# A change to a kernel

A Trainium2 kernel in raw Bass. Each change is traced through the code before it is run; then its result is given, and at the end why.

## The inputs

From the reference program:

~~~python
D_MODEL = 1024
BATCH = 1
SEQ = 1024
DEPTH = 1
ATT_HEADS = 8
ATT_KV_HEADS = 2
ATT_HEAD_DIM = 64
ATT_WIDTH = ATT_HEADS * ATT_HEAD_DIM
WINDOW = 128
ATT_BLOCK = 128
N_BUCKETS = 32
MAX_DISTANCE = 128
ML_HEADS = 4
ML_DQK = 64
ML_DV = 128
ML_WIDTH = ML_HEADS * ML_DV
ML_CHUNK = 64
CONV_K = 4
D_MIX = ATT_WIDTH + ML_WIDTH
IN_SPLITS = [ATT_WIDTH, ATT_KV_HEADS * ATT_HEAD_DIM, ATT_KV_HEADS * ATT_HEAD_DIM,
             ML_HEADS * ML_DQK, ML_HEADS * ML_DQK, ML_WIDTH, ML_WIDTH, ML_HEADS, ML_HEADS]
N_IN = sum(IN_SPLITS)
SPLIT_POINTS = [int(v) for v in np.cumsum(IN_SPLITS)[:-1]]
N_GROUPS = 4
EXPERTS_PER_GROUP = 4
N_EXPERTS = N_GROUPS * EXPERTS_PER_GROUP
TOP_K = 2
D_FF_EXPERT = 512
EPS = 1e-6
kernel_name = "hymba_swa_mlstm_hier_moe"
_drawn_inputs = setup_inputs
def setup_inputs(seed: int = 0) -> dict:
    key = jax.random.key(seed)
    ks = jax.random.split(key, 20)
    f32 = jnp.float32
    nrm = lambda k, shape, s: jax.random.normal(k, shape, f32) * s
    gate_b = jnp.concatenate([
        nrm(ks[9], (DEPTH, ML_HEADS), 0.1),
        jnp.linspace(3.0, 6.0, ML_HEADS, dtype=f32)[None, :] + nrm(ks[10], (DEPTH, ML_HEADS), 0.1)], axis=-1)
    return {
        "x": nrm(ks[0], (BATCH, SEQ, D_MODEL), 1.0),
        "rel_bias": nrm(ks[1], (N_BUCKETS, ATT_HEADS), 0.5),
        "norm_mix_g": 1.0 + nrm(ks[2], (DEPTH, D_MODEL), 0.02),
        "w_in": nrm(ks[3], (DEPTH, D_MODEL, N_IN), D_MODEL ** -0.5),
        "q_norm_g": 1.0 + nrm(ks[4], (DEPTH, ATT_HEAD_DIM), 0.02),
        "k_norm_g": 1.0 + nrm(ks[5], (DEPTH, ATT_HEAD_DIM), 0.02),
        "attn_sink": nrm(ks[6], (DEPTH, ATT_HEADS), 0.5),
        "conv_w": nrm(ks[7], (DEPTH, CONV_K, 2 * ML_HEADS * ML_DQK), CONV_K ** -0.5),
        "conv_b": nrm(ks[8], (DEPTH, 2 * ML_HEADS * ML_DQK), 0.02),
        "gate_b": gate_b,
        "mlstm_norm_g": 1.0 + nrm(ks[11], (DEPTH, ML_WIDTH), 0.02),
        "w_out": nrm(ks[12], (DEPTH, D_MIX, D_MODEL), D_MIX ** -0.5),
        "norm_ffn_g": 1.0 + nrm(ks[13], (DEPTH, D_MODEL), 0.02),
        "w_router_group": nrm(ks[14], (DEPTH, D_MODEL, N_GROUPS), D_MODEL ** -0.5),
        "b_router_group": nrm(ks[15], (DEPTH, N_GROUPS), 0.01),
        "w_router_expert": nrm(ks[16], (DEPTH, D_MODEL, N_EXPERTS), D_MODEL ** -0.5),
        "b_router_expert": nrm(ks[17], (DEPTH, N_EXPERTS), 0.01),
        "w_gate": nrm(ks[18], (DEPTH, N_EXPERTS, D_MODEL, D_FF_EXPERT), D_MODEL ** -0.5),
        "w_up": nrm(jax.random.fold_in(ks[18], 1), (DEPTH, N_EXPERTS, D_MODEL, D_FF_EXPERT), D_MODEL ** -0.5),
        "w_down": nrm(ks[19], (DEPTH, N_EXPERTS, D_FF_EXPERT, D_MODEL), D_FF_EXPERT ** -0.5),
    }
def setup_inputs(seed=0):
    import zlib
    import numpy as np
    out = dict(_drawn_inputs(seed))
    spreads = {}
    factors = {'q_norm_g': 6.43,
     'k_norm_g': 6.996,
     'attn_sink': 64.0,
     'conv_b': 2.866,
     'mlstm_norm_g': 10.103,
     'b_router_group': 62.3,
     'b_router_expert': 14.593,
     'norm_ffn_g': 3.235}
    for name, (base, spread) in spreads.items():
        noise = np.random.default_rng([zlib.crc32(name.encode()), seed]).standard_normal(out[name].shape)
        drawn = base * np.exp(spread * noise) if base else spread * noise
        out[name] = __import__('jax').numpy.asarray(drawn.astype(out[name].dtype))
    for name, factor in factors.items():
        out[name] = (out[name] * factor).astype(out[name].dtype)
    return out
~~~

## The kernel

This version passes the check below. Parts that the changes do not touch are left out, as marked.

~~~python
import concourse.bass as bass
from concourse import mybir
from contextlib import ExitStack
def hymba_layer_program(nc, x, rel_bias, norm_mix_g, w_in, q_norm_g, k_norm_g, attn_sink, conv_w, conv_b,
                        gate_b, mlstm_norm_g, w_out, norm_ffn_g, w_router_group, b_router_group,
                        w_router_expert, b_router_expert, w_gate, w_up, w_down, bucket_onehot, out):
    F32 = mybir.dt.float32
    I32 = mybir.dt.int32
    U32 = mybir.dt.uint32
    F32R = mybir.dt.float32r
    ALU = mybir.AluOpType
    ACT = mybir.ActivationFunctionType
    AX = mybir.AxisListType.X
    P = 128
    S, D = x.shape[1], x.shape[2]
    TILES = S // P
    KC = D // P
# ... lines 18 to 20 left out
    AW = HEADS * HD
    KVW = KVH * HD
    MH = gate_b.shape[1] // 2
    CH = conv_w.shape[2]
    TAPS = conv_w.shape[1]
    CC = CH // P
# ... lines 27 to 30 left out
    PAIRS = MH // 2
    NG = w_router_group.shape[2]
    NE = w_router_expert.shape[2]
    EPG = NE // NG
    FF = w_gate.shape[3]
    FC = FF // P
    HALF = D // 2
    EPS = 1e-6
# ... lines 39 to 46 stand in the diff
    with ctx:
        def sb(name, shape, dt=F32):
            return ctx.enter_context(nc.sbuf_tensor(name, shape, dt))
        def pb(name):
            return ctx.enter_context(nc.psum_tensor(name, [P, 512], F32))
        def sems(names):
            return [ctx.enter_context(nc.semaphore(n)) for n in names.split()]
# ... lines 54 to 68 stand in the diff
        h2T = hnT
        wres = sb("w_res", [P, KC * NRES])
        wi = wres[:, :].rearrange("p (k n) -> p k n", k=KC)
# ... lines 72 to 75 left out
        osgT = sb1("osg", [P, FC, P])
        osg = osgT[:, :, :].rearrange("p a b -> p (a b)")
        qn = sb1("qn", [P, G, KVH, HD])
        kn = sb1("kn", [P, KVH, HD])
        gt = sb1("gt", [P, 64])
# ... lines 81 to 87 stand in the diff
        rpart = sb("rpart", [P, P])
        rsel = sb("rsel", [P, NG + NE])
# ... lines 90 to 109 left out
        warm = sb("warm", [1, 2])
# ... lines 111 to 131 left out
        qk = sb("qk", [P, CC, P])
# ... lines 133 to 140 left out
        darg = sb("darg", [P, MH, P])
# ... lines 142 to 147 left out
        hden, hd2, hrr, hsn = (sb(f"h_{n}", [P, MH]) for n in ("den", "den_sq", "scale", "num_sq"))
# ... lines 149 to 155 left out
        rl = sb("rl", [P, TILES, NG + NE])
        pay = sb("pay", [P, TILES, 2, 2], I32)
# ... lines 158 to 166 stand in the diff
        pieces_of = lambda b, n: [b[:, i * PW:(i + 1) * PW] for i in range(n)]
        slot = [*pieces_of(wres, 6), slot_b[:, 0:PW], junk, gffn[:, :], xin[:, 0, :], xin[:, 1, :], h2[:, :]]
        slot_in = [*pieces_of(bias[:, :, :].rearrange("p h k -> p (h k)"), 2), h2[:, :], junk] * 2 + [h2[:, :], junk] * 2
        slot_out = [*pieces_of(wres, 6), gmix[:, :], wres[:, 0:PW]]
        ints = sb("ints", [P, NI + TILES], I32)
        route_e = sb("route_e", [P, TILES * (NG + 1)])
        iota_f, iota_m = sb("iota_f", [P, NI]), sb("iota_m", [P, NG])
        off_e = sb("off_e", [P, TILES + 1, NE])
        Mall = sqk[:, 0:TILES * NE]
# ... lines 176 to 181 stand in the diff
         st_tab, st_zero) = sems("ld_xnorm ld_x0 ld_x1 ld_gain ld_gain_ffn ld_mix st_mix ld_wkvg ld_wconv ld_wrouter ld_consts ld_relbias "
                                 "ld_bias st_brow st_h st_ffn st_table st_zero")
        LDX = [ld_x0, ld_x1]
        (pool_const, pe_brow, dve_brow, pe_bias, dve_bias) = sems("pool_const pe_brow dve_brow pe_bias dve_bias")
        (pe_qkT, pe_hnT, pe_s0, pe_s1, pe_kvg, pe_g, pe_pT0, pe_pT1, pe_q, pe_pv0, pe_o, pe_cin, pe_st,
         pe_vm, pe_h, pe_u, pe_om, pe_mixT, pe_y0, pe_y1, pe_h2T, pe_r) = sems(
            "pe_qkT pe_hnT pe_s0 pe_s1 pe_kvg pe_g pe_pT0 pe_pT1 pe_q pe_pv0 pe_o pe_cin pe_st "
            "pe_vm pe_h pe_u pe_om pe_mixT pe_y0 pe_y1 pe_h2T pe_r")
        (act_v, act_qT, act_ssx, act_ln, act_hnT, act_p0, act_g, act_kvg, act_pT0, act_D, act_p1, act_q,
         act_pT1, act_cin, act_vm, act_mixT, act_qk, act_om, act_ssh, act_h2T, act_ssn) = sems(
            "act_v act_qT act_ssx act_ln act_hnT act_p0 act_g act_kvg act_pT0 act_D act_p1 act_q "
            "act_pT1 act_cin act_vm act_mixT act_qk act_om act_ssh act_h2T act_ssn")
        (dve_kg, dve_az, dve_hn, dve_nm0, dve_L0, dve_L1, dve_nm1, dve_ca, dve_hnT, dve_gT, dve_darg, dve_qg,
         dve_pT0, dve_pT1, dve_kw, dve_att, dve_sd, dve_qkn, dve_C, dve_mix, dve_mixT, dve_h,
         dve_h0, dve_hn2, dve_h2T, dve_rl, dve_cy, dve_sqk, dve_hss) = sems(
            "dve_kg dve_az dve_hn dve_nm0 dve_L0 dve_L1 dve_nm1 dve_ca dve_hnT dve_gT dve_darg dve_qg "
            "dve_pT0 dve_pT1 dve_kw dve_att dve_sd dve_qkn dve_C dve_mix dve_mixT dve_h "
            "dve_h0 dve_hn2 dve_h2T dve_rl dve_cy dve_sqk dve_hss")
        (pool_wr, pe_rp, act_rp) = sems("pool_router_pad pe_router_parts act_router_parts")
        (pool_rx, pool_rqk, pool_rhm, pool_rh, dve_const, dve_den) = sems("pool_rx pool_rqk pool_rhm pool_rh dve_const dve_den")
        (dve_chain, act_chain, pool_chain) = sems("dve_chain act_chain pool_chain")
        (dve_M, pe_pos, dve_pay, st_rows, dve_tab, dve_exps, act_exps) = sems(
            "dve_masks pe_positions dve_payload st_rows dve_tables dve_exponents act_exponentials")
# ... lines 205 to 213 stand in the diff
            return (j // RH) * G + r * RH + j % RH
        def round_heads(per_head, r):
            return per_head[:, :].rearrange("p (g r j) -> p g r j", g=KVH, r=G // RH)[:, :, r, :]
        def wait(eng, sem, value):
            if not (isinstance(value, int) and value <= 0):
                eng.wait_ge(sem, value)
        class Chain:
            def __init__(self, eng, sem):
                self.eng, self.sem, self.base, self.n, self.start = eng, sem, 0, 0, 0
# ... lines 223 to 225 left out
            def at(self, base):
                self.base, self.n = self.start + base, 0
            def __call__(self, ins):
                self.n += 1
                ins.then_inc(self.sem, 1)
                self.wait(self.sem, self.base + self.n)
        def tiles(eng, body, chain=None, per_tile=0):
            base = 0
            def one(t, u, main, nxt, ahead, at):
# ... lines 235 to 250 left out
        def tiles2(eng, body, chain=None, per_tile=0):
# ... lines 252 to 269 left out
        def _(sp):
# ... lines 271 to 284 left out
            for src, dst in ((q_norm_g[0, :].partition_broadcast(P), gq[:, :]),
# ... lines 286 to 294 left out
                with nc.allow_non_contiguous_dma("small constants"):
                    sp.dma_start(dst, src).then_inc(ld_c, 16)
            sp.wait_ge(dve_brow, 1)
            sp.dma_start(bias_rows, brow[:, :]).then_inc(st_brow, 16)
            sp.wait_ge(pool_const, 6)
            for dst in (out, ffn_in):
# ... lines 301 to 307 stand in the diff
            for i in range(4, 8):
# ... lines 309 to 312 left out
            sp.dma_start(bias[:, :, :], bass.AP(tensor=bias_rows.tensor, offset=0,
# ... lines 314 to 391 left out
            sp.wait_ge(pe_h2T, TILES)
# ... lines 393 to 399 stand in the diff
                    sp.wait_ge(*lo_ready(e - 1, i))
                    load_piece(e, i)
        @block.gpsimd
        def _(pool):
            chain = Chain(pool, pool_chain)
            chain(pool.memset(ident[:, :], 0.0))
            chain(pool.affine_select(out=ident[:, :], in_=ident[:, :], compare_op=ALU.not_equal, fill=1.0,
                                     base=0, pattern=[[-1, P]], channel_multiplier=1))
            chain(pool.memset(flip, 0.0))
            chain(pool.affine_select(out=flip, in_=flip, compare_op=ALU.not_equal, fill=1.0,
                                     base=1 - P, pattern=[[1, P]], channel_multiplier=1))
            chain(pool.memset(tri[:, :], 0.0))
            chain(pool.affine_select(out=tri[:, :], in_=tri[:, :], compare_op=ALU.is_ge, fill=NEG,
                                     base=0, pattern=[[1, P]], channel_multiplier=-1))
            pool.memset(mhalf[:, :], -0.5).then_inc(pool_const, 1)
            chain(pool.memset(rsel[:, :], 0.0))
            for q in range(4):
                chain(pool.affine_select(out=rsel[:, :], in_=rsel[:, :], compare_op=ALU.not_equal, fill=1.0,
                                         base=-q * WRC, pattern=[[-1, NG + NE]], channel_multiplier=1))
            pool.memset(wr[:, :, NG + NE:], 0.0).then_inc(pool_wr, 1)
            chain(pool.memset(selh[:, :, :], 0.0))
            chain(pool.affine_select(out=selh[:, :, :], in_=selh[:, :, :], compare_op=ALU.not_equal, fill=1.0,
                                     base=0, pattern=[[-1, MH], [0, P]], channel_multiplier=1))
            chain(pool.memset(selp[:, :, :], 0.0))
            sv = selp[:, :, :].rearrange("h c (a b) -> h c a b", a=2)
            chain(pool.affine_select(out=sv, in_=sv, compare_op=ALU.not_equal, fill=1.0, base=0,
                                     pattern=[[-2, PAIRS], [-1, 2], [0, P // 2]], channel_multiplier=1))
            pool.memset(warm[:, :], 0.0)
# ... lines 428 to 434 stand in the diff
            for e, n in ((eps_d, D), (eps_hd, HD), (eps_dv, DV)):
# ... lines 436 to 440 left out
            pool.memset(vm[:, :, DV:VE], 1.0).then_inc(pool_const, 1)
# ... lines 442 to 469 left out
            def body2(t, u, first, last):
                pool.wait_ge(act_ssh, t + 1)
                rsqrt(rsh[:, :], ssh[:, :], pool_rh, eps_d)
                if last:
                    pool.wait_ge(st_tab, 16)
# ... lines 475 to 478 left out
            def gather():
# ... lines 480 to 518 stand in the diff
                last = pool.value_load(tabi[0:1, LAST + e:LAST + e + 1] if isinstance(e, int) else
# ... lines 520 to 531 stand in the diff
        def _(act):
            chain = Chain(act, act_chain)
            def cp(dst, src):
                return act.activation(dst, src, ACT.Copy)
            def hn_high(t):
                act.wait_ge(act_hnT, t + 2)
                act.wait_ge(dve_hnT, t + 2)
                cp(mxh[:, :, :], hnT[:, :, :]).then_inc(act_hnh, 1)
            def in_high(i):
                act.wait_ge(ld_piece[i], 16)
                cp(whi[:, i * PW:(i + 1) * PW], slot_in[i]).then_inc(hi0, 1)
            def out_high(i):
                act.wait_ge(ld_piece[i], 32)
                act.wait_ge(pe_om, TILES)
                act.activation(whi[:, i * PW:(i + 1) * PW], slot_out[i], ACT.Copy,
                               scale=gml[:, i - AW // P:i - AW // P + 1] if i >= AW // P else 1.0).then_inc(hi0, 1)
# ... lines 548 to 554 stand in the diff
                               ACT.Exp).then_inc(act_exps, 1)
# ... lines 556 to 562 left out
            def body(t, u, main, nxt, ahead):
                v = 1 - u
                if nxt:
                    act.wait_ge(pe_hnT, t + 2)
                    wait(act, pe_om, t + 1)
                    cp(hnT[:, 0:4, :].rearrange("p a b -> p (a b)"), T0[:, :]).then_inc(act_hnT, 1)
# ... lines 569 to 680 left out
            sg = cy[:, :, :].rearrange("p a b -> p (a b)")
            HF = FF // 2
            def silu(t, half):
# ... lines 684 to 705 stand in the diff
                    sem, n = split_free(i)
                    act.wait_ge(sem, last * (FC + 1) + n + 1 if i < 2 * FC else last * FC + n)
                at = order(i) * PW
                cp(whi[:, at:at + PW], slot[i]).then_inc(act_hi, 1)
# ... lines 710 to 713 left out
            act.wait_ge(dve_tab, 1)
            rows_hi(0)
# ... lines 716 to 730 stand in the diff
                last = act.value_load(tabi[0:1, LAST + e:LAST + e + 1] if isinstance(e, int) else
# ... lines 732 to 738 stand in the diff
                def split(a, b):
                    for i in range(a, b):
                        split_hi(e + 1, i, last)
                tile(last, split)
            tile(inner_tiles(NE - 1), lambda a, b: None)
        @block.tensor
        def _(pe):
            def transposes(src, dst):
# ... lines 747 to 750 left out
                ins.then_inc(dst, 1)
            def three(out_, ah, al, bh, bl, start, stop):
                pe.matmul(out_, ah, bh, start=start, stop=False)
                pe.matmul(out_, ah, bl, start=False, stop=False)
                return pe.matmul(out_, al, bh, start=False, stop=stop)
# ... lines 756 to 981 left out
            pe.wait_ge(dve_tab, 1)
            HF = FF // 2
            gu_hi, lo_a = (w[:, 0:2 * FC * PW].rearrange("p (g k n) -> p g k n", g=2, k=KC)
                            for w in (whi, wlo))
            dn_hi, lo_b = (w[:, 2 * FC * PW:].rearrange("p (c n) -> p c n", c=FC)
                            for w in (whi, wlo))
            def rows_T(t):
                pe.wait_ge(ld_g, 16 * (t + 1))
                wait(pe, dve_mx, 2 * t)
                transposes(xg, pe_mx)
            def hidden_T(t, half):
                pe.wait_ge(dve_mh, 2 * t + half + 1)
                if half == 0:
                    wait(pe, dve_hT, 2 * t)
                for c in range(2):
# ... lines 997 to 1003 stand in the diff
                    cols = slice(half * HF, (half + 1) * HF)
                    for k in range(KC):
# ... lines 1006 to 1037 stand in the diff
        @block.vector
        def _(dve):
            chain = Chain(dve, dve_chain)
            dve.wait_ge(pool_const, 6)
            dve.wait_ge(pe_brow, 1)
            dve.tensor_copy(brow[:, P:2 * P], X0[0:HEADS, 0:P]).then_inc(dve_brow, 1)
            dve.wait_ge(ld_gn, 16)
            chain(dve.tensor_scalar(gmix[:, :], gmix[:, :], float(D) ** 0.5, None, ALU.mult))
# ... lines 1046 to 1053 left out
            new = Space([lg[:, :, :].rearrange("p a b -> p (a b)"), vm[:, :, :].rearrange("p a b -> p (a b)"),
                         qk[:, :, :].rearrange("p a b -> p (a b)"), hnT[:, :, :].rearrange("p a b -> p (a b)")])
            def tt(out_, a, b, op):
                chain(dve.tensor_tensor(out_, a, b, op))
            def route(a, b, n):
                T_ = b - a
# ... lines 1060 to 1111 left out
                MC = T_ * NE
                pos, dst = new(MC), new(2 * T_).rearrange("p (t c) -> p t c", c=2)
                for t in range(T_):
                    tt(off_e[:, a + t + 1, :], off_e[:, a + t, :], O0[:, 2 * P + t * NE:2 * P + (t + 1) * NE], ALU.add)
                p3 = pos.rearrange("p (t e) -> p t e", e=NE)
                tt(p3, O0[:, 0:MC].rearrange("p (t e) -> p t e", e=NE), off_e[:, a:b, :], ALU.add)
                chain(dve.scalar_tensor_tensor(p3, iota_f[:, 0:NE].unsqueeze(1).to_broadcast([P, T_, NE]), float(S), p3,
                                               ALU.mult, ALU.add))
                for c in range(2):
# ... lines 1121 to 1131 stand in the diff
                dve.tensor_tensor(mxl[:, :, :], hnT[:, :, :], mxh[:, :, :].bitcast(F32), ALU.subtract)\
                    .then_inc(dve_hnl, 1)
# ... lines 1134 to 1142 stand in the diff
                dve.tensor_tensor(wlo[:, at], slot_in[i], whi[:, at].bitcast(F32), ALU.subtract).then_inc(lo0, 1)
            def out_low(i):
                dve.wait_ge(hi0, PIECES + i + 1)
                at = slice(i * PW, (i + 1) * PW)
                g = gml[:, i - AW // P:i - AW // P + 1] if i >= AW // P else 1.0
                dve.scalar_tensor_tensor(wlo[:, at], slot_out[i], g, whi[:, at].bitcast(F32), ALU.mult,
                                         ALU.subtract).then_inc(lo0, 1)
# ... lines 1150 to 1353 left out
            chain(dve.tensor_scalar(gffn[:, :], gffn[:, :], float(D) ** 0.5, None, ALU.mult))
# ... lines 1355 to 1359 left out
            route(TILES - 2, TILES, 2)
# ... lines 1361 to 1370 stand in the diff
            chain(dve.tensor_scalar(te, te, 1.0, None, ALU.add))
# ... lines 1372 to 1390 stand in the diff
            HF = FF // 2
            def hidden(t, half):
                cols = slice(half * HF, (half + 1) * HF)
                dve.wait_ge(act_silu, 2 * t + half + 1)
                wait(dve, pe_hT, 2 * t)
                dve.tensor_tensor(mh[:, cols], sg[:, cols], (J0, J1)[half][:, HF:], ALU.mult).then_inc(dve_mh, 1)
            def rows_lo(t):
# ... lines 1398 to 1415 stand in the diff
                dve.tensor_tensor(wlo[:, at], slot[i], whi[:, at].bitcast(F32),
                                  ALU.subtract).then_inc(lo_ready(e, i)[0], 1)
# ... lines 1418 to 1436 stand in the diff
                last = dve.value_load(tabi[0:1, LAST + e:LAST + e + 1] if isinstance(e, int) else
# ... lines 1438 to 1451 stand in the diff
                    for i in range(a, b):
                        split_lo(e + 1, i)
                tile(last, split)
            tile(inner_tiles(NE - 1), lambda a, b: None)
# ... lines 1456 to 1487 left out
~~~

## The check

Each version is built for the chip and then run in the instruction-level simulator with its race detector on. The run must end, and the outputs must be finite and agree with the reference within bounds. A version can fail by a data race, a semaphore race, a deadlock, NaN or inf, wrong values, a read of memory that it has not written, or a refusal by the build. The simulator fills memory that was never written with NaN and refuses most reads of bytes that still belong to an earlier tile.

## Change 1, to the kernel above

~~~diff
--- before.py
+++ after.py
@@ -39,8 +39,10 @@
     NEG = -1.0e30
     NBK = rel_bias.shape[0]
     RLEN = 3 * P
-    MAXT = 2 * S // P + NE
-    TCOLS = NE * S // P + 2
+    HP = P // 2
+    HT = S // HP
+    MAXT = NE + (2 * S - 2 * P) // HP
+    TCOLS = NE * HT + 2
     OUTR = S + P
     x2 = x.rearrange("b s d -> (b s) d")
     ctx = ExitStack()
@@ -54,15 +56,17 @@
         bias_rows = nc.dram_tensor("bias_rows", (HEADS, RLEN), F32, kind="Internal").ap()
         mix_rows = nc.dram_tensor("mix_rows", (S, D), F32, kind="Internal").ap()
         ffn_in = nc.dram_tensor("ffn_in", (OUTR, D), F32, kind="Internal").ap()
-        table = nc.dram_tensor("table", (P * TCOLS, 2), I32, kind="Internal").ap()
-        table_v = table.rearrange("(p a) c -> p a c", p=P)
+        table = nc.dram_tensor("table", (HP * TCOLS, 2), I32, kind="Internal").ap()
+        table_v = table.rearrange("(p a) c -> p a c", p=HP)
         KVG = 2 * KVW + 2 * MH
         NIN = w_in.shape[2]
         NRES = KVG + CH
         PIECES, PW = 3 * FC, 2 * FF
         OUTP = D // P
         whi, wlo = sb("w_high", [P, PIECES * PW], F32R), sb("w_low", [P, PIECES * PW], F32R)
-        mxh, mxl = sb("rows_high", [P, KC, P], F32R), sb("rows_low", [P, KC, P], F32R)
+        rows_split = sb("rows_split", [P, KC, 2, P], F32R)
+        mxh, mxl = (rows_split[:, :, i, :] for i in range(2))
+        rows_pair = rows_split[:, :, :, :].rearrange("p k s n -> p k (s n)")[:, :, HP:HP + P]
         MX = [(mxh, mxl), tuple(w[:, OUTP * PW:(OUTP + 1) * PW].rearrange("p (k n) -> p k n", k=KC)
                                 for w in (whi, wlo))]
         hnT = sb("hnT", [P, KC, P])
@@ -81,7 +85,9 @@
         kTw = sb1("kTw", [P, 2, P])
         vw = sb1("vw", [P, 2, KVW])
         overlaid.close()
-        mhh, mhl = sb("hidden_high", [P, FC, P], F32R), sb("hidden_low", [P, FC, P], F32R)
+        hid_split = sb("hidden_split", [P, FC, 2, P], F32R)
+        mhh, mhl = (hid_split[:, :, i, :] for i in range(2))
+        hid_pair = hid_split[:, :, :, :].rearrange("p k s n -> p k (s n)")[:, :, HP:HP + P]
         slot_b = sb("slot_b", [P, G * P + KVW + 64 + 2 * P + 2 * KVW])
         WRC = P // 4
         wr = sb("wr", [P, KC, WRC])
@@ -158,9 +164,9 @@
         desti = sb("desti", [P, TILES, 2], I32)
         xg = hn
         yb = lg[:, :, :].rearrange("p a b -> p (a b)")
-        NI = MAXT + 2
-        FIRST, LAST, ROWS = 0, NE, 2 * NE
-        tabi = sb("tabi", [1, 2 * NE + NI], I32)
+        NI = MAXT + 3
+        FIRST, LAST, ROWS, UPPER = 0, NE, 2 * NE, 2 * NE + NI
+        tabi = sb("tabi", [1, 2 * NE + 2 * NI], I32)
         rows = sb("rows", [P, TCOLS, 2], I32)
         row_g, row_s = sb("row_g", [P, 1], I32), sb("row_s", [P, 1], I32)
         wt_t = sb("wt_t", [P, 2], F32)
@@ -176,6 +182,8 @@
         onesm = kvg[:, 0:P]
         strict = darg[:, 0, :]
         mh = q_sb
+        fold = hnT[0:HP, :, :].rearrange("p a b -> p (a b)")
+        y_fold = (qk[0:HP, :, :].rearrange("p a b -> p (a b)"), darg[0:HP, :, :].rearrange("p a b -> p (a b)"))
         T0, T1, J0, J1, S0, S1, O0, X0 = [pb(f"bank_{n}") for n in "t0 t1 j0 j1 s0 s1 o0 x0".split()]
         TB = [T0, T1]
         (ld_xn, ld_x0, ld_x1, ld_gn, ld_gf, ld_mix, st_mix, ld_w0, ld_w2, ld_wr, ld_c, ld_rb, ld_bias, st_brow, st_h, st_h2,
@@ -205,9 +213,9 @@
         (hi0, lo0, act_hnh, dve_hnl) = sems("hi_proj lo_proj act_hn_high dve_hn_low")
         ld_piece = sems(" ".join(f"ld_piece{j}" for j in range(PIECES)))
         (ld_rows, ld_g, st_y, act_hi, lo_ready_w, pe_mx, pe_gup, pe_hT, pe_dnp, act_silu, act_mx, act_hT, act_y,
-         dve_mh, dve_mx, dve_hT, dve_y, pool_rowg, dve_wt) = sems(
+         dve_mh, dve_mx, dve_hT, dve_y, pool_rowg, dve_wt, act_fold, dve_fold) = sems(
             "ld_rows ld_gathered st_y act_hi lo_ready_w pe_mx pe_gateup pe_hT pe_down act_silu act_mx act_hT act_y "
-            "dve_mh dve_mx dve_hT dve_y pool_rowg dve_wt")
+            "dve_mh dve_mx dve_hT dve_y pool_rowg dve_wt act_fold dve_fold")
         block = ctx.enter_context(nc.Block())
         RH = G // KVH
         def round_head(r, j):
@@ -301,7 +309,7 @@
                 for half in range(2):
                     sp.dma_start(dst[S:, half * HALF:(half + 1) * HALF],
                                  cy[:, :, :].rearrange("p a b -> p (a b)")).then_inc(st_zero, 16)
-            sp.dma_start(table_v, rows[:, :, :]).then_inc(st_tab, 16)
+            sp.dma_start(table_v, rows[0:HP, :, :]).then_inc(st_tab, 16)
             sp.wait_ge(pe_hnT, 1)
             sp.dma_start(hn[:, :], x2[P:2 * P, :]).then_inc(ld_xn, 16)
             sp.dma_start(wi[:, :, KVG:], w_v[:, :, a0:a0 + CH]).then_inc(ld_w2, 16)
@@ -393,7 +401,8 @@
             sp.wait_ge(st_h2, 16 * TILES)
             load_piece(0, 11)
             sp.wait_ge(st_rows, 16 * 2 * TILES)
-            sp.dma_start(rows[:, :, :], table_v).then_inc(ld_rows, 16)
+            sp.dma_start(rows[0:HP, :, :], table_v).then_inc(ld_rows, 16)
+            sp.dma_start(rows[HP:, :, :], table_v).then_inc(ld_rows, 16)
             sp.wait_ge(pe_mx, 1)
             with sp.Fori(1, NE) as e:
                 for i in range(PIECES):
@@ -428,7 +437,8 @@
             pool.memset(ones_s[:, :], 1.0).then_inc(pool_const, 1)
             pool.memset(brow[:, :], NEG).then_inc(pool_const, 1)
             chain(pool.memset(rows[:, :, 1], 0))
-            pool.iota(rows[:, :, 0], pattern=[[0, TCOLS]], base=S, channel_multiplier=1).then_inc(pool_const, 1)
+            pool.iota(rows[0:HP, :, 0].rearrange("p (a b) -> p a b", b=2), pattern=[[0, TCOLS // 2], [HP, 2]], base=S,
+                      channel_multiplier=1).then_inc(pool_const, 1)
             pool.memset(cy[:, :, :], 0.0).then_inc(pool_const, 1)
             pool.iota(ints[:, 0:NI], pattern=[[1, NI]], base=0, channel_multiplier=0)
             pool.iota(ints[:, NI:], pattern=[[P, TILES]], base=0, channel_multiplier=1)
@@ -480,39 +490,46 @@
                 pool.indirect_dma_start(
                     out=xg[:, :], out_offset=None, in_=ffn_in,
                     in_offset=bass.IndirectOffsetOnAxis(ap=row_g[:, 0:1].bitcast(U32), axis=0)).then_inc(ld_g, 16)
-            def scatter_add():
+            def scatter_add(n):
                 pool.indirect_dma_start(
-                    out=out, out_offset=bass.IndirectOffsetOnAxis(ap=row_s[:, 0:1].bitcast(U32), axis=0),
-                    in_=yb[:, :], in_offset=None, compute_op=ALU.add).then_inc(st_y, 16)
-            def pick(dst, t):
-                at = tabi[0:1, ROWS + t:ROWS + t + 1] if isinstance(t, int) else tabi[0:1, bass.ds(t + ROWS, 1)]
-                col = pool.value_load(at, min_val=0, max_val=TCOLS - 1)
-                pool.tensor_copy(dst[:, :], rows[:, bass.ds(col, 1), 0:1].rearrange(
-                    "p a c -> p (a c)")).then_inc(pool_rowg, 1)
+                    out=out, out_offset=bass.IndirectOffsetOnAxis(ap=row_s[0:n, 0:1].bitcast(U32), axis=0),
+                    in_=yb[0:n, :], in_offset=None, compute_op=ALU.add).then_inc(st_y, 16)
+            def row_column(at):
+                col = pool.value_load(tabi[0:1, at:at + 1] if isinstance(at, int) else tabi[0:1, bass.ds(at, 1)],
+                                      min_val=0, max_val=TCOLS - 1)
+                return rows[:, bass.ds(col, 1), 0:1].rearrange("p a c -> p (a c)")
+            def pick_gather(t):
+                pool.tensor_copy(row_g[0:HP, :], row_column(t + ROWS)[0:HP, :])
+                pool.tensor_copy(row_g[HP:, :], row_column(t + UPPER)[HP:, :]).then_inc(pool_rowg, 1)
+            def pick_store(t, n):
+                ins = pool.tensor_copy(row_s[0:HP, :], row_column(t + ROWS)[0:HP, :])
+                if n == P:
+                    ins = pool.tensor_copy(row_s[HP:, :], row_column(t + UPPER)[HP:, :])
+                ins.then_inc(pool_rowg, 1)
             pool.wait_ge(st_h2, 16 * TILES)
             pool.wait_ge(pe_h2T, TILES)
-            pool.wait_ge(ld_rows, 16)
-            pool.tensor_copy(row_g[:, :], rows[:, 0, 0:1]).then_inc(pool_rowg, 1)
+            pool.wait_ge(dve_tab, 1)
+            pool.wait_ge(ld_rows, 32)
+            pick_gather(0)
             pool.wait_ge(pool_rowg, 1)
             gather()
-            pool.wait_ge(dve_tab, 1)
             pool.wait_ge(ld_g, 16)
-            pick(row_g, 1)
+            pick_gather(1)
             pool.wait_ge(pool_rowg, 2)
             pool.wait_ge(pe_mx, 1)
             gather()
             pool.wait_ge(st_h, 16 * TILES)
-            def tile(t):
+            def tile(t, n):
                 pwait(ld_g, 16 * t + 32)
-                pick(row_g, t + 2)
+                pick_gather(t + 2)
                 pwait(pool_rowg, 2 * t + 3)
                 pwait(pe_mx, t + 2)
                 gather()
                 pwait(act_y, t + 1)
                 pwait(dve_y, t + 1)
-                pick(row_s, t)
+                pick_store(t, n)
                 pwait(pool_rowg, 2 * t + 4)
-                scatter_add()
+                scatter_add(n)
             def inner_tiles(e):
                 first = pool.value_load(tabi[0:1, FIRST + e:FIRST + e + 1] if isinstance(e, int) else
                                         tabi[0:1, bass.ds(e + FIRST, 1)], min_val=0, max_val=MAXT - 1)
@@ -520,12 +537,12 @@
                                        tabi[0:1, bass.ds(e + LAST, 1)], min_val=0, max_val=MAXT - 1)
                 with pool.If(first < last):
                     with pool.Fori(first, last) as t:
-                        tile(t)
+                        tile(t, HP)
                 return last
             with pool.Fori(0, NE - 1) as e:
-                tile(inner_tiles(e))
+                tile(inner_tiles(e), P)
             end = inner_tiles(NE - 1)
-            tile(end)
+            tile(end, P)
             pwait(st_y, 16 * end + 16)
             pwait(ld_g, 16 * end + 48)
         @block.scalar
@@ -548,7 +565,7 @@
             def mix_high(t, u):
                 act.wait_ge(pe_mixT, t + 1)
                 for b in range(2):
-                    cp(MX[u][0][:, 4 * b:4 * b + 4, :].rearrange("p a b -> p (a b)"), TB[b][:, :]).then_inc(act_mixT, 1)
+                    cp(MX[u][0][:, 4 * b:4 * b + 4, :], TB[b][:, :].rearrange("p (a b) -> p a b", a=4)).then_inc(act_mixT, 1)
             def route_exp(count, n):
                 act.wait_ge(dve_exps, n)
                 act.activation(route_e[:, 0:count * (NG + 1)], route_e[:, 0:count * (NG + 1)],
@@ -684,22 +701,36 @@
                 act.wait_ge(pe_gup, (FC + 1) * t + (1 if half == 0 else FC + 1))
                 wait(act, dve_mh, 2 * t)
                 act.activation(sg[:, half * HF:(half + 1) * HF], (J0, J1)[half][:, 0:HF], ACT.Silu).then_inc(act_silu, 1)
+            def fold_hi(t, half):
+                act.wait_ge(pe_gup, (FC + 1) * t + (1 if half == 0 else FC + 1))
+                wait(act, dve_mh, 2 * t)
+                cp(fold[:, half * FF:(half + 1) * FF], (J0, J1)[half][HP:, :]).then_inc(act_fold, 1)
+            def silu_half(t, half):
+                act.wait_ge(dve_fold, 2 * t + half + 1)
+                act.activation(sg[0:HP, half * HF:(half + 1) * HF], fold[:, half * FF:half * FF + HF],
+                               ACT.Silu).then_inc(act_silu, 1)
             def rows_hi(t):
                 act.wait_ge(pe_mx, t + 1)
                 if not (isinstance(t, int) and t == 0):
                     act.wait_ge(pe_gup, (FC + 1) * t)
                 for b in range(2):
-                    cp(mxh[:, 4 * b:4 * b + 4, :].rearrange("p a b -> p (a b)"), TB[b][:, :]).then_inc(act_mx, 1)
-            def hidden_hi(t, half):
+                    cp(mxh[:, 4 * b:4 * b + 4, :], TB[b][:, :].rearrange("p (a b) -> p a b", a=4)).then_inc(act_mx, 1)
+            def hidden_hi(t, half, n):
                 act.wait_ge(pe_hT, 2 * t + half + 1)
                 wait(act, pe_dnp, FC * t)
-                cp(mhh[:, 2 * half:2 * half + 2, :].rearrange("p a b -> p (a b)"),
-                   (S0, X0)[half][:, 0:HF]).then_inc(act_hT, 1)
+                cp(mhh[:, 2 * half:2 * half + 2, P - n:],
+                   (S0, X0)[half][:, 0:HF].rearrange("p (a b) -> p a b", a=2)[:, :, 0:n]).then_inc(act_hT, 1)
             def weigh(t):
                 act.wait_ge(pe_dnp, FC * (t + 1))
                 act.wait_ge(dve_wt, t + 1)
                 act.wait_ge(st_y, 16 * t)
                 act.activation(yb[:, 0:HALF], S1[:, :], ACT.Copy, scale=wt_t[:, 0:1]).then_inc(act_y, 1)
+            def weigh_half(t):
+                act.wait_ge(pe_dnp, FC * (t + 1))
+                act.wait_ge(dve_wt, t + 1)
+                wait(act, dve_y, t)
+                act.activation(y_fold[0], S1[HP:, :], ACT.Copy, scale=wt_t[HP:, 0:1])
+                act.activation(y_fold[1], O0[HP:, :], ACT.Copy, scale=wt_t[HP:, 0:1]).then_inc(act_y, 1)
             def split_hi(e, i, last):
                 act.wait_ge(ld_piece[i], e * 16 + (48 if i < OUTP else 32))
                 if last is not None:
@@ -716,15 +747,24 @@
             def tile(t, split):
                 act.activation(warm[:, 0:1], warm[:, 1:2], ACT.Silu)
                 silu(t, 0)
+                act.sem_inc(act_fold, 2)
                 split(0, 2)
-                hidden_hi(t, 0)
+                hidden_hi(t, 0, P)
                 split(2, 3)
                 silu(t, 1)
-                hidden_hi(t, 1)
+                hidden_hi(t, 1, P)
                 rows_hi(t + 1)
                 split(3, 2 * FC)
                 weigh(t)
                 split(2 * FC, PIECES)
+            def half_tile(t):
+                act.activation(warm[:, 0:1], warm[:, 1:2], ACT.Silu)
+                for half in range(2):
+                    fold_hi(t, half)
+                    silu_half(t, half)
+                    hidden_hi(t, half, HP)
+                rows_hi(t + 1)
+                weigh_half(t)
             def inner_tiles(e):
                 first = act.value_load(tabi[0:1, FIRST + e:FIRST + e + 1] if isinstance(e, int) else
                                        tabi[0:1, bass.ds(e + FIRST, 1)], min_val=0, max_val=MAXT - 1)
@@ -732,7 +772,7 @@
                                       tabi[0:1, bass.ds(e + LAST, 1)], min_val=0, max_val=MAXT - 1)
                 with act.If(first < last):
                     with act.Fori(first, last) as t:
-                        tile(t, lambda a, b: None)
+                        half_tile(t)
                 return last
             with act.Fori(0, NE - 1) as e:
                 last = inner_tiles(e)
@@ -997,7 +1037,10 @@
                     ins = pe.transpose((S0, X0)[half][:, c * P:(c + 1) * P],
                                        mh[:, half * HF + c * P:half * HF + (c + 1) * P], ident[:, :])
                 ins.then_inc(pe_hT, 1)
-            def tile(t, e):
+            def both(out_, a, bh, bl, start, stop):
+                pe.matmul(out_, a, bh, start=start, stop=False)
+                return pe.matmul(out_, a, bl, start=False, stop=stop)
+            def tile(t, e, n, split_at, down_at):
                 pe.wait_ge(dve_mx, 2 * t + 2)
                 wait(pe, dve_mh, 2 * t)
                 for half, bank in enumerate((J0, J1)):
@@ -1006,32 +1049,43 @@
                         if half == 0 and k % 2 == 0:
                             for i in (k, k + 1):
                                 pe.wait_ge(*lo_ready(e, i))
-                        ins = three(bank[:, :], mxh[:, k, :], mxl[:, k, :], gu_hi[:, :, k, cols], lo_a[:, :, k, cols],
-                                    k == 0, k == KC - 1)
+                        if n == P:
+                            ins = three(bank[:, :], mxh[:, k, :], mxl[:, k, :], gu_hi[:, :, k, cols], lo_a[:, :, k, cols],
+                                        k == 0, k == KC - 1)
+                        else:
+                            ins = both(bank[:, :], rows_pair[:, k, :], gu_hi[:, :, k, cols], lo_a[:, :, k, cols],
+                                       k == 0, k == KC - 1)
                         if half == 1 and k % 2 == 1:
                             ins.then_inc(pe_gup, 1)
-                        if half == 1 and k == KC // 2 - 1:
+                        if half == 1 and k == split_at:
                             hidden_T(t, 0)
                     if half == 0:
                         ins.then_inc(pe_gup, 1)
                 rows_T(t + 1)
-                hidden_T(t, 1)
                 wait(pe, act_y, t)
                 wait(pe, dve_y, t)
                 for c in range(FC):
+                    if c == down_at:
+                        hidden_T(t, 1)
                     if c % 2 == 0:
                         pe.wait_ge(dve_hT, 2 * t + c // 2 + 1)
                     pe.wait_ge(*lo_ready(e, 2 * FC + c))
                     for half, b in enumerate((S1, O0)):
                         cols = slice(half * HALF, (half + 1) * HALF)
-                        ins = three(b[:, :], mhh[:, c, :], mhl[:, c, :], dn_hi[:, c, cols], lo_b[:, c, cols],
-                                    c == 0, c == FC - 1)
+                        if n == P:
+                            ins = three(b[:, :], mhh[:, c, :], mhl[:, c, :], dn_hi[:, c, cols], lo_b[:, c, cols],
+                                        c == 0, c == FC - 1)
+                        else:
+                            ins = both(b[:, :], hid_pair[:, c, :], dn_hi[:, c, cols], lo_b[:, c, cols],
+                                       c == 0, c == FC - 1)
                     ins.then_inc(pe_dnp, 1)
             def expert(e):
                 first = pe.value_load(tabi[0:1, bass.ds(e + FIRST, 1)], min_val=0, max_val=MAXT - 1)
                 last = pe.value_load(tabi[0:1, bass.ds(e + LAST, 1)], min_val=0, max_val=MAXT - 1)
-                with pe.Fori(first, last + 1) as t:
-                    tile(t, e)
+                with pe.If(first < last):
+                    with pe.Fori(first, last) as t:
+                        tile(t, e, HP, KC - 2, 2)
+                tile(last, e, P, 5, 1)
             rows_T(0)
             with pe.Fori(0, NE) as e:
                 expert(e)
@@ -1121,11 +1175,11 @@
                     tt(full[c], full[c], pos, ALU.mult)
                     chain(dve.tensor_reduce(dst[:, :, c], full[c].rearrange("p (t e) -> p t e", e=NE), AX, ALU.add))
                 q = new(2 * T_).rearrange("p (t c) -> p t c", c=2)
-                chain(dve.tensor_scalar(q, dst, 1.0 / P, -0.5 + 0.5 / P, ALU.mult, ALU.add))
+                chain(dve.tensor_scalar(q, dst, 1.0 / HP, -0.5 + 0.5 / HP, ALU.mult, ALU.add))
                 chain(dve.tensor_scalar(q, q, 1.5 * 2.0 ** 23, None, ALU.add))
                 dve.tensor_scalar(dst, dst, float(TCOLS), None, ALU.mult)
                 chain(dve.tensor_scalar(q, q, -1.5 * 2.0 ** 23, None, ALU.add))
-                chain(dve.scalar_tensor_tensor(dst, q, -float(P * TCOLS - 1), dst, ALU.mult, ALU.add))
+                chain(dve.scalar_tensor_tensor(dst, q, -float(HP * TCOLS - 1), dst, ALU.mult, ALU.add))
                 dve.tensor_copy(desti[:, a:b, :], dst).then_inc(dve_pay, 1)
             def hn_low(t):
                 dve.wait_ge(act_hnh, t + 2)
@@ -1134,9 +1188,8 @@
             def mix_low(t, u):
                 for b in range(2):
                     dve.wait_ge(act_mixT, 2 * t + b + 1)
-                    dve.tensor_tensor(MX[u][1][:, 4 * b:4 * b + 4, :].rearrange("p a b -> p (a b)"), TB[b][:, :],
-                                      MX[u][0][:, 4 * b:4 * b + 4, :].bitcast(F32).rearrange("p a b -> p (a b)"),
-                                      ALU.subtract).then_inc(dve_mixT, 1)
+                    dve.tensor_tensor(MX[u][1][:, 4 * b:4 * b + 4, :], TB[b][:, :].rearrange("p (a b) -> p a b", a=4),
+                                      MX[u][0][:, 4 * b:4 * b + 4, :].bitcast(F32), ALU.subtract).then_inc(dve_mixT, 1)
             def in_low(i):
                 dve.wait_ge(hi0, i + 1)
                 at = slice(i * PW, (i + 1) * PW)
@@ -1361,10 +1414,11 @@
             one = slice(0, 1)
             T_ = TILES
             cnt = off_e[one, T_, :]
-            cmp = new(NE * (T_ - 1))[one, :].rearrange("p (e k) -> p e k", e=NE)
-            thr = new(T_ - 1)[one, :]
-            chain(dve.tensor_scalar(thr, iota_f[one, 1:T_], float(P), None, ALU.mult))
-            tt(cmp, cnt.unsqueeze(2).to_broadcast([1, NE, T_ - 1]), thr.unsqueeze(1).to_broadcast([1, NE, T_ - 1]),
+            NH = HT - 2
+            cmp = new(NE * NH)[one, :].rearrange("p (e k) -> p e k", e=NE)
+            thr = new(NH)[one, :]
+            chain(dve.tensor_scalar(thr, iota_f[one, 0:NH], float(HP), float(P), ALU.mult, ALU.add))
+            tt(cmp, cnt.unsqueeze(2).to_broadcast([1, NE, NH]), thr.unsqueeze(1).to_broadcast([1, NE, NH]),
                ALU.is_gt)
             te, cum = new(NE)[one, :], new(NE)[one, :]
             chain(dve.tensor_reduce(te, cmp, AX, ALU.add))
@@ -1372,19 +1426,22 @@
             on = new(NE)[one, :]
             chain(dve.memset(on, 1.0))
             chain(dve.tensor_tensor_scan(cum, on, te, 0.0, ALU.mult, ALU.add))
-            NTL = NI
-            big = new(NTL * NE)[one, :].rearrange("p (t e) -> p t e", e=NE)
-            et, fs = new(NTL)[one, :], new(NTL)[one, :]
-            tt(big, cum.unsqueeze(1).to_broadcast([1, NTL, NE]),
-               iota_f[one, 0:NTL].unsqueeze(2).to_broadcast([1, NTL, NE]), ALU.is_le)
+            NTL = NI - 1
+            big = new(NI * NE)[one, :].rearrange("p (t e) -> p t e", e=NE)
+            et, fs, full_at = new(NI)[one, :], new(NI)[one, :], new(NTL)[one, :]
+            tt(big, cum.unsqueeze(1).to_broadcast([1, NI, NE]),
+               iota_f[one, 0:NI].unsqueeze(2).to_broadcast([1, NI, NE]), ALU.is_le)
             chain(dve.tensor_reduce(et, big, AX, ALU.add))
-            tt(big, big, te.unsqueeze(1).to_broadcast([1, NTL, NE]), ALU.mult)
+            tt(big, big, te.unsqueeze(1).to_broadcast([1, NI, NE]), ALU.mult)
             chain(dve.tensor_reduce(fs, big, AX, ALU.add))
-            chain(dve.tensor_scalar(et, et, float(S // P), None, ALU.mult))
-            tt(et, et, iota_f[one, 0:NTL], ALU.add)
-            tt(et, et, fs, ALU.subtract)
-            chain(dve.tensor_scalar(et, et, float(TCOLS - 1), None, ALU.min))
-            chain(dve.tensor_copy(tabi[:, ROWS:ROWS + NTL], et))
+            chain(dve.scalar_tensor_tensor(fs, iota_f[one, 0:NI], 2.0, fs, ALU.add, ALU.subtract))
+            at_full = new(NTL)[one, :]
+            tt(at_full, et[:, 1:NI], et[:, 0:NTL], ALU.subtract)
+            chain(dve.scalar_tensor_tensor(full_at, at_full, -1.0, fs[:, 0:NTL], ALU.add, ALU.mult))
+            chain(dve.scalar_tensor_tensor(et[:, 0:NTL], et[:, 0:NTL], float(HT), full_at, ALU.mult, ALU.subtract))
+            chain(dve.tensor_scalar(et[:, 0:NTL], et[:, 0:NTL], float(TCOLS - 2), None, ALU.min))
+            chain(dve.tensor_copy(tabi[:, ROWS:ROWS + NTL], et[:, 0:NTL]))
+            chain(dve.tensor_tensor(tabi[:, UPPER:UPPER + NTL], et[:, 0:NTL], at_full, ALU.add))
             chain(dve.tensor_tensor(tabi[:, FIRST:FIRST + NE], cum, te, ALU.subtract))
             dve.tensor_scalar(tabi[:, LAST:LAST + NE], cum, -1.0, None, ALU.add).then_inc(dve_tab, 1)
             sg = cy[:, :, :].rearrange("p a b -> p (a b)")
@@ -1398,18 +1455,36 @@
                 for b in range(2):
                     dve.wait_ge(act_mx, 2 * t + b + 1)
                     at = slice(4 * b, 4 * b + 4)
-                    dve.tensor_tensor(mxl[:, at, :].rearrange("p a b -> p (a b)"), TB[b][:, :],
-                                      mxh[:, at, :].bitcast(F32).rearrange("p a b -> p (a b)"), ALU.subtract).then_inc(dve_mx, 1)
-            def hidden_lo(t, half):
+                    dve.tensor_tensor(mxl[:, at, :], TB[b][:, :].rearrange("p (a b) -> p a b", a=4),
+                                      mxh[:, at, :].bitcast(F32), ALU.subtract).then_inc(dve_mx, 1)
+            def hidden_lo(t, half, n):
                 dve.wait_ge(act_hT, 2 * t + half + 1)
                 at = slice(2 * half, 2 * half + 2)
-                dve.tensor_tensor(mhl[:, at, :].rearrange("p a b -> p (a b)"), (S0, X0)[half][:, 0:HF],
-                                  mhh[:, at, :].bitcast(F32).rearrange("p a b -> p (a b)"), ALU.subtract).then_inc(dve_hT, 1)
+                dve.tensor_tensor(mhl[:, at, 0:n], (S0, X0)[half][:, 0:HF].rearrange("p (a b) -> p a b", a=2)[:, :, 0:n],
+                                  mhh[:, at, P - n:].bitcast(F32), ALU.subtract).then_inc(dve_hT, 1)
+            def fold_lo(t, half):
+                dve.wait_ge(act_fold, 2 * t + half + 1)
+                at = slice(half * FF, (half + 1) * FF)
+                dve.tensor_tensor(fold[:, at], (J0, J1)[half][0:HP, :], fold[:, at], ALU.add).then_inc(dve_fold, 1)
+            def hidden_half(t, half):
+                dve.wait_ge(act_silu, 2 * t + half + 1)
+                wait(dve, pe_hT, 2 * t)
+                cols = slice(half * HF, (half + 1) * HF)
+                dve.tensor_tensor(mh[0:HP, cols], sg[0:HP, cols], fold[:, half * FF + HF:(half + 1) * FF],
+                                  ALU.mult).then_inc(dve_mh, 1)
             def weigh(t):
                 dve.wait_ge(pe_dnp, FC * (t + 1))
                 dve.wait_ge(dve_wt, t + 1)
                 dve.wait_ge(st_y, 16 * t)
                 dve.tensor_scalar(yb[:, HALF:], O0[:, :], wt_t[:, 0:1], None, ALU.mult).then_inc(dve_y, 1)
+            def weigh_half(t):
+                dve.wait_ge(act_y, t + 1)
+                dve.wait_ge(dve_wt, t + 1)
+                dve.wait_ge(st_y, 16 * t)
+                for half, b in enumerate((S1, O0)):
+                    ins = dve.scalar_tensor_tensor(yb[0:HP, half * HALF:(half + 1) * HALF], b[0:HP, :], wt_t[0:HP, 0:1],
+                                                   y_fold[half], ALU.mult, ALU.add)
+                ins.then_inc(dve_y, 1)
             def split_lo(e, i):
                 dve.wait_ge(act_hi, e * PIECES + (i + 1))
                 at = slice(order(i) * PW, order(i) * PW + PW)
@@ -1418,19 +1493,36 @@
             def tile(t, split):
                 wait(dve, act_y, t)
                 wait(dve, dve_y, t)
-                col = dve.value_load(tabi[0:1, bass.ds(t + ROWS, 1)], min_val=0, max_val=TCOLS - 1)
-                dve.tensor_copy(wt_t[:, 0:1], rows[:, bass.ds(col, 1), 1:2].rearrange("p a c -> p (a c)")
-                                .bitcast(F32)).then_inc(dve_wt, 1)
+                col = dve.value_load(tabi[0:1, bass.ds(t + ROWS, 1)], min_val=0, max_val=TCOLS - 2)
+                for h in range(2):
+                    ins = dve.tensor_copy(wt_t[h * HP:(h + 1) * HP, 0:1], rows[h * HP:(h + 1) * HP, bass.ds(col + h, 1), 1:2]
+                                          .rearrange("p a c -> p (a c)").bitcast(F32))
+                ins.then_inc(dve_wt, 1)
                 hidden(t, 0)
+                dve.sem_inc(dve_fold, 2)
                 split(0, 1)
-                hidden_lo(t, 0)
+                hidden_lo(t, 0, P)
                 split(1, 2)
                 hidden(t, 1)
-                hidden_lo(t, 1)
+                hidden_lo(t, 1, P)
                 rows_lo(t + 1)
                 split(2, 2 * FC)
                 weigh(t)
                 split(2 * FC, PIECES)
+            def half_tile(t):
+                wait(dve, act_y, t)
+                wait(dve, dve_y, t)
+                col = dve.value_load(tabi[0:1, bass.ds(t + ROWS, 1)], min_val=0, max_val=TCOLS - 2)
+                for h in range(2):
+                    ins = dve.tensor_copy(wt_t[h * HP:(h + 1) * HP, 0:1], rows[h * HP:(h + 1) * HP, bass.ds(col, 1), 1:2]
+                                          .rearrange("p a c -> p (a c)").bitcast(F32))
+                ins.then_inc(dve_wt, 1)
+                for half in range(2):
+                    fold_lo(t, half)
+                    hidden_half(t, half)
+                    hidden_lo(t, half, HP)
+                rows_lo(t + 1)
+                weigh_half(t)
             def inner_tiles(e):
                 first = dve.value_load(tabi[0:1, FIRST + e:FIRST + e + 1] if isinstance(e, int) else
                                        tabi[0:1, bass.ds(e + FIRST, 1)], min_val=0, max_val=MAXT - 1)
@@ -1438,14 +1530,14 @@
                                       tabi[0:1, bass.ds(e + LAST, 1)], min_val=0, max_val=MAXT - 1)
                 with dve.If(first < last):
                     with dve.Fori(first, last) as t:
-                        tile(t, lambda a, b: None)
+                        half_tile(t)
                 return last
             for i in range(2 * FC):
                 split_lo(0, i)
             rows_lo(0)
             for i in range(2 * FC, PIECES):
                 split_lo(0, i)
-            dve.wait_ge(ld_rows, 16)
+            dve.wait_ge(ld_rows, 32)
             with dve.Fori(0, NE - 1) as e:
                 last = inner_tiles(e)
                 def split(a, b):
~~~

### Trace

1. Hunks in order.
- Sizes: `HP`=64, `HT`=16, `MAXT`=16+1792/64=44 and `TCOLS`=258.
- `table` becomes 64*258 rows. `rows_split` and `hid_split` hold high and low side by side, and pair views take columns 64..191.
- `NI`=47, and `UPPER` extends `tabi`. `fold` lies on hnT, `y_fold` on qk and darg. New semaphores are `act_fold` and `dve_fold`.
- SP stores `rows[0:HP]` and loads two halves (`ld_rows` to 32). The pool iota changes.
- Pool gets two-part picks and a scatter of n rows.
- ACT, PE and DVE get half tiles in the inner loop. PE moves both `hidden_T` calls.
- `route` uses HP, and the table arithmetic changes.

2. Addresses. For d = e*1024+pos, q = round(d/64 - 0.4921875). d=64k gives k-0.492, so k; d=64k+63 gives k+0.492, so k. The row is (d-64q)*258+q, at most about 4.2M in the intermediates, below 2^24 and therefore exact. It addresses partition d%64, column d//64 of `table_v`. An expert owns columns 16e..16e+15.

3. Tile counts. Thresholds are 128, 192, ..., 960 (14 of them), then `te` adds 1. Count 128 gives 1 tile, 129 gives 2, 1024 gives 15. Is `MAXT` enough? An expert with m extra tiles needs at least 65+64m rows. Two experts give at most 28 extras, and three need 195+64M <= 2048, so M is again 28. The total is at most 44, last index 43. Picks reach t+2 = 45, and `NTL`=46 covers 0..45.

4. Table. Take te = 3 for expert 0. Indices 0, 1, 2 have et = 0 and the next is 1, so `at_full` is 0, 0, 1. `fs` becomes t+2-first = 2, 3, 4 and `full_at` = -2, -3, 0. The columns are 2, 3, 0, and UPPER is 2, 3, 1. Half tiles take columns 2 and up, and the final full tile takes 0 and 1. The last real tile (expert 15) has `at_full`=1 and column 240. Past the end 256+local+2 is clamped to 256, with UPPER also 256, in range. The same order is used by `tile(last, ...)` on every engine.

5. Dummy rows. The iota writes 1024+p+64*(column parity) on partitions 0..63. A full tile scatters an even and an odd column, so the dummies are 1024..1151 without repetition, below `OUTR`. A half tile scatters 64 distinct rows. The Trainium skill's warning about repeated scatter indices is respected, since the repeated rows of a half tile are only gathered.

6. Are the upper `rows` partitions read before they are written? Their column 0 has no iota, but SP loads `rows[HP:, :, :]`, and both Pool and DVE wait `ld_rows` 32. The initial store reads only `rows[0:HP]`, both fields written before `pool_const` 6. `pick_gather(0)` now reads `tabi`, and `pool.wait_ge(dve_tab, 1)` was moved before it.

7. Half-tile mathematics. Gathered partitions 64..127 repeat tokens 0..63. The pair view gives stationary columns 0..63 = high of tokens 64..127 (the repeats) and 64..127 = low of tokens 0..63. `both` multiplies by bh and bl, so J[0:64]+J[64:128] is the full product. `fold` is 64 by 1024: each half has 256 gate columns, then 256 up columns, as `silu_half` and `hidden_half` slice them. For the hidden rows, high goes to columns `P - n:` = 64.. and low to 0..63, exactly the bytes of `hid_pair`. The weights of both halves come from the same column in `half_tile`, and from col and col+1 in the full tile.

8. The transpose reads all of `mh`, while `hidden_half` writes only partitions 0..63. Could never-written bytes enter? `mh` is `q_sb`, used by the mixer; its writer lines are left out. Those rows land in output columns 64..127 of the transpose, and only `0:n` is read. A residual doubt remains about coverage of the upper partitions, though the q projection produces 128 token rows.

9. Fold counts, tiles 0 half, 1 full, 2 half. Tile 0: `act_fold` 1, 2. Tile 1: `sem_inc` gives 4. Tile 2 waits 5, and only its own `cp` can supply that. Could the sequencer's `sem_inc` overtake? Tile 1's `silu` wait on `pe_gup` needs PE past `dve_mh` 2, so tile 0's fold waits are already met. `dve_fold` is symmetrical through `act_silu`.

10. Banks. ACT reads J[HP:], then DVE reads J[0:HP] after `act_fold`. PE rewrites J after `dve_mh` 2t+2. ACT reads S1 and O0, DVE follows at `act_y` t+1, and PE's next down product waits `act_y` and `dve_y`. S0/X0 are rewritten only after `dve_hT` 2t+2. No two engines meet in one bank.

11. SBUF reuse. `fold` at t+1 waits `dve_mh` 2(t+1), after the last DVE read. `y_fold` at t+1 waits `dve_y` t+1. ACT omits `st_y` in `weigh_half`, but DVE alone writes `yb` there and waits it; the next pick of `row_s` needs `dve_y`, hence the earlier scatter. `fold`'s routing contents are finished by `dve_tab`, which ACT awaits.

12. Two copies, one increment: `row_g[0:HP]` carries none. The Trainium skill's GPSIMD page says cores run separately, but here the reader is a DMA issued after the second copy's completion over all eight cores. Each core takes its instructions in sequence, so lower cores have finished the first copy before answering for the second. ACT's pair into `y_fold` is on a strict FIFO engine.

13. Deadlock? Full tile: PE signals k=1, 3, 5 before `hidden_T(t, 0)`; ACT's `split(0, 2)` precedes `hidden_hi` and needs early `pe_gup` values, now more available. `split_free` itself is left out. PE then runs down chunk 0, needing `dve_hT` 2t+1 from `hidden_lo(t, 0)`, whose chain does not need `hidden_T(t, 1)`. Chunk 2 waits 2t+2 after it. Half tile: chunks 0 and 1 need only half 0, `hidden_T(t, 1)` comes at c=2 before its wait. `pe_gup` is still 5 per tile, `pe_dnp` 4, `pe_hT` 2. Nothing circular.

14. Operands. ACT reads PSUM partitions 64.. with scale `wt_t[HP:]`, aligned with the input, and writes partitions 0... DVE two-input forms all start at partition 0, avoiding the quadrant warning, with at most one PSUM input each. Pair views are contiguous 128-column runs. SBUF grows by roughly 1.4 KiB; the total cannot be formed. `new` takes 1224 instead of 779 floats; `Space` and its earlier use are left out, so exhaustion is a remaining doubt.

15. Weighing. No printed line yields a fault. The riskiest new access is DVE's fold of J[0:HP] beside ACT's read of the same bank, closed by `dve.wait_ge(act_fold, 2 * t + half + 1)`. Remaining risks are the scratch `Space` and `q_sb` coverage. The forecast is a pass.

Verdict before the run: it passes the check (chance of passing: 80 in 100).

### Result

The version failed with a data race.

~~~text
RaceCondition: Serialization hazard (Pool instruction with Q7 core 4 reading SBUF partitions 64-79 then Pool instruction with Q7 core 0 reading SBUF partitions 64-79): the earlier instruction completes at semaphore $231 >= 48 and engine Pool has only waited for $231 >= 32 when the current instruction issues; two Q7 cores both reading, or both writing, the same 16 SBUF partitions at the same time can corrupt data and hang the Pool engine (seen on trn2 hardware). Make the Pool engine wait for the earlier instruction's completion before it issues the current one.
Earlier instruction:
I-906 :  PL DMACopy out=[dt.float32@hn_set:[[1024, 128], [1, 1024]]] in=[dt.float32@ffn_in_set:[[1024, 1152], [1, 1024]], dt.uint32@row_g_set:[[1, 128], [1, 1]], R[Pool_last_index_904]] queue=qPoolDynamic mode=Copy oob_is_err=True cce_op=AluOpType.bypass single_packet=False ant_dge_precooked=False  update:S[ld_gathered]+=16
Current instruction:
I-950 :  PL TensorCopy out=[dt.int32@row_s_set+64:[[1, 64], [1, 1]]] in=[dt.int32@rows_set:R[Pool_tmp_957][[516, 64], [1, 1]]]  update:S[pool_rowg]++1
~~~

## Trying a fix

Both instructions are Pool's. I-906 is the gather issued after `pick_gather`; its Q7 core 4 reads `row_g` partitions 64-79. I-950 is the upper copy of `pick_store`. Cores are counted from the operand's start partition, so a copy starting at partition 64 gives 64-79 to core 0. Pool last waited for `ld_g` 32, while this gather reaches 48, so both may read together. The change set this off by adding copies with `[HP:, :]`; the old copy started at 0. `pick_gather` has the same slip beside an unfinished full-tile scatter, whose core 4 reads `row_s`. A repair must start every pick at partition 0: copy the `UPPER` column over all partitions, wait, then overwrite the lower half. Waiting for each transfer instead would undo the overlap.

~~~diff
--- before.py
+++ after.py
@@ -499,22 +499,18 @@
                                       min_val=0, max_val=TCOLS - 1)
                 return rows[:, bass.ds(col, 1), 0:1].rearrange("p a c -> p (a c)")
-            def pick_gather(t):
-                pool.tensor_copy(row_g[0:HP, :], row_column(t + ROWS)[0:HP, :])
-                pool.tensor_copy(row_g[HP:, :], row_column(t + UPPER)[HP:, :]).then_inc(pool_rowg, 1)
-            def pick_store(t, n):
-                ins = pool.tensor_copy(row_s[0:HP, :], row_column(t + ROWS)[0:HP, :])
-                if n == P:
-                    ins = pool.tensor_copy(row_s[HP:, :], row_column(t + UPPER)[HP:, :])
-                ins.then_inc(pool_rowg, 1)
+            def pick(dst, t, count):
+                picked = pool.wait_ge if isinstance(t, int) else pwait
+                pool.tensor_copy(dst[:, :], row_column(t + UPPER)).then_inc(pool_rowg, 1)
+                picked(pool_rowg, count + 1)
+                pool.tensor_copy(dst[0:HP, :], row_column(t + ROWS)[0:HP, :]).then_inc(pool_rowg, 1)
+                picked(pool_rowg, count + 2)
             pool.wait_ge(st_h2, 16 * TILES)
             pool.wait_ge(pe_h2T, TILES)
             pool.wait_ge(dve_tab, 1)
             pool.wait_ge(ld_rows, 32)
-            pick_gather(0)
-            pool.wait_ge(pool_rowg, 1)
+            pick(row_g, 0, 0)
             gather()
             pool.wait_ge(ld_g, 16)
-            pick_gather(1)
-            pool.wait_ge(pool_rowg, 2)
+            pick(row_g, 1, 2)
             pool.wait_ge(pe_mx, 1)
             gather()
@@ -522,12 +518,10 @@
             def tile(t, n):
                 pwait(ld_g, 16 * t + 32)
-                pick_gather(t + 2)
-                pwait(pool_rowg, 2 * t + 3)
+                pick(row_g, t + 2, 4 * t + 4)
                 pwait(pe_mx, t + 2)
                 gather()
                 pwait(act_y, t + 1)
                 pwait(dve_y, t + 1)
-                pick_store(t, n)
-                pwait(pool_rowg, 2 * t + 4)
+                pick(row_s, t, 4 * t + 6)
                 scatter_add(n)
             def inner_tiles(e):
~~~

Every pick now starts at partition 0, so core 4 serves 64-79 in copies, gather and scatter alike. The wait between the copies orders their overlapping writes. `pool_rowg` rises by 4 per tile after 4 at the start, matching the counts. Half tiles have equal columns, and their scatter still uses 64 rows. The left-out `pwait` likely accepts the new expressions. Faults hidden so far, in `mh` coverage or the fold buffers, remain the main risk. Chance of passing: 72 in 100.

The patched version was refused by the build.

~~~text
IndexError: slice (Some(32), Some(33), None) for dimension 1 is out of range [0, 32] for [1, 32]
  line 539, in _: tile(end, P)
  line 525, in tile: pick(row_s, t, 4 * t + 6)
  line 506, in pick: picked(pool_rowg, count + 2)
  line 456, in pwait: pool.tensor_tensor(tick[:, len(ticks):len(ticks) + 1], mhalf[0:1, 0:1], mhalf[0:1, 0:1], ALU.mult)
~~~

### A second try, on top of the first

The build refused the first patch before any race check, so its cause is neither confirmed nor refuted; the patch itself fell short. Each `pwait` call takes a new column of `tick` at build time, and `tick` has 32, indices 0 to 31. `tile` is built four times. With six such waits each plus two final ones there was room; the patch made it eight, or 32 calls. The message asks for column 32 in the last wait of `tile(end, P)`, so likely one column was taken earlier, and the two final waits would also be refused. The definition is left out. A repair can order the two copies without a further column. The inner wait can be a plain `pool.wait_ge`, the form `body2` and the other engines use, restoring six `pwait` calls per tile.

~~~diff
--- before.py
+++ after.py
@@ -502,5 +502,5 @@
                 picked = pool.wait_ge if isinstance(t, int) else pwait
                 pool.tensor_copy(dst[:, :], row_column(t + UPPER)).then_inc(pool_rowg, 1)
-                picked(pool_rowg, count + 1)
+                pool.wait_ge(pool_rowg, count + 1)
                 pool.tensor_copy(dst[0:HP, :], row_column(t + ROWS)[0:HP, :]).then_inc(pool_rowg, 1)
                 picked(pool_rowg, count + 2)
~~~

Six `pwait` calls per tile and two at the end use as many columns as change 1 did, and change 1 built. The plain wait still holds the lower copy until the upper one has completed, and the counts stay 4 per tile. The new risk is why the left-out helper writes to `tick` at all; a register-valued plain wait on Pool should do the same ordering. A fault in `mh` or the fold buffers may still show. Chance of passing: 72 in 100.

The patched version passed the check.

The pass confirms that picks starting at partition 0 clear the race, and that a plain wait fits where `pwait` had run out of `tick` columns; the patched version was not run on a chip. This cures the fault and keeps the gather's overlap. It gives up the single 64-row copy of a half tile: every pick is now two copies with a wait between, and no run tried the two copies without that wait. "A repair must start every pick at partition 0" is false: Pool could wait for the transfer. The first patch guessed at `pwait`, whose definition is left out.

## Why change 1 failed

The rule comes from the message. Two Q7 cores must not read, or write, the same 16 partitions at once, and a compute instruction's cores are counted from its start partition. Before the change `pick` copied `dst[:, :]` from partition 0, so core k kept to its own 16k to 16k+15, as in the gather. A chip is exposed too, by the message's report; this kernel was not run on one.

The trace in hindsight. Step 12 stopped short. It looked only at whether `row_g` was complete before its gather, and that part holds, but it took this to settle the question of the cores. A 64-partition copy from partition 64 uses cores 0 to 3 on partitions 64-127. The step never compared such a copy with an indirect DMA that Pool had issued and not yet waited for.

The printed code showed the gap. In `tile`, `gather()` precedes `pick_store(t, n)`, with waits only on `act_y` and `dve_y` between them. The `pick` before the change had the same overlap, and the patched version keeps it, but there every core stays on its own partitions.

Step 14 checked start partitions for ACT and DVE, not for Pool. Step 15 was therefore wrong that no printed line yields a fault, and it named DVE's fold as the riskiest new access instead of the split Pool copies.

To carry over. For each Pool compute instruction, above all one that starts above partition 0, work out which Q7 core serves each 16 partitions. Compare that with every Pool instruction, indirect DMAs included, whose completion Pool has not yet waited for.
